# A change to a kernel

A Trainium2 kernel in raw Bass. Each change is traced through the code before it is run; then its result is given, and at the end why.

## The inputs

From the reference program:

~~~python
D_MODEL = 2048
BATCH = 1
SEQ = 256
DEPTH = 2
CHUNK = 64
N_A = DEPTH // 2
N_B = DEPTH - N_A
POOL_WINDOWS = (2, 4, 8, 16)
N_POOL_GROUPS = len(POOL_WINDOWS)
POOL_GC = D_MODEL // N_POOL_GROUPS
HEAD_DIM = 64
N_HEADS = D_MODEL // HEAD_DIM
KV_HEADS = N_HEADS // 8
GROUP = N_HEADS // KV_HEADS
WINDOW = 128
WIN_CHUNKS = WINDOW // CHUNK
ROT_DIM = HEAD_DIM // 4
ROPE_THETA = 500000.0
D_FF = ((8 * D_MODEL // 3 + 255) // 256) * 256
EPS = 1e-5
NEG = -1e30
kernel_name = "yoco_pool_swa_sink_hybrid"
_drawn_inputs = setup_inputs
def setup_inputs(seed: int = 0) -> dict:
    key = jax.random.key(seed)
    ks = jax.random.split(key, 16)
    f32 = jnp.float32
    D, F = D_MODEL, D_FF
    nrm = lambda k, shape, fan: jax.random.normal(k, shape, f32) * (fan ** -0.5)
    gain = lambda k, shape: 1.0 + 0.02 * jax.random.normal(k, shape, f32)
    return {
        "x": jax.random.normal(ks[0], (BATCH, SEQ, D), f32),
        "pool_norm": gain(ks[1], (N_A, D)),
        "pool_w": nrm(ks[2], (N_A, N_POOL_GROUPS, POOL_GC, POOL_GC), POOL_GC),
        "pool_b": 0.02 * jax.random.normal(ks[3], (N_A, N_POOL_GROUPS, POOL_GC), f32),
        "pool_scale": 0.5 + 0.1 * jax.random.normal(ks[4], (N_A, D), f32),
        "kv_norm": gain(ks[5], (D,)),
        "w_kv": nrm(ks[6], (D, 2 * KV_HEADS * HEAD_DIM), D),
        "attn_norm": gain(ks[7], (N_B, D)),
        "w_q": nrm(ks[8], (N_B, D, N_HEADS * HEAD_DIM), D),
        "sinks": jax.random.normal(ks[9], (N_B, N_HEADS), f32),
        "w_o": nrm(ks[10], (N_B, N_HEADS * HEAD_DIM, D), N_HEADS * HEAD_DIM),
        "ffn_norm": gain(ks[11], (DEPTH, D)),
        "w_gate": nrm(ks[12], (DEPTH, D, F), D),
        "w_up": nrm(ks[13], (DEPTH, D, F), D),
        "w_down": nrm(ks[14], (DEPTH, F, D), F),
        "final_norm": gain(ks[15], (D,)),
    }
def setup_inputs(seed=0):
    import zlib
    import numpy as np
    out = dict(_drawn_inputs(seed))
    spreads = {}
    factors = {'pool_norm': 5.41,
     'pool_b': 4.382,
     'kv_norm': 8.0,
     'attn_norm': 8.0,
     'sinks': 8.0,
     'ffn_norm': 2.925,
     'final_norm': 2.751}
    for name, (base, spread) in spreads.items():
        noise = np.random.default_rng([zlib.crc32(name.encode()), seed]).standard_normal(out[name].shape)
        drawn = base * np.exp(spread * noise) if base else spread * noise
        out[name] = __import__('jax').numpy.asarray(drawn.astype(out[name].dtype))
    for name, factor in factors.items():
        out[name] = (out[name] * factor).astype(out[name].dtype)
    return out
~~~

## The kernel

This version passes the check below. Parts that the changes do not touch are left out, as marked.

~~~python
from contextlib import ExitStack
from dataclasses import dataclass
import numpy as np
import concourse.bass as bass
from concourse import mybir
F32 = mybir.dt.float32
F32R = mybir.dt.float32r
ALU = mybir.AluOpType
ACT = mybir.ActivationFunctionType
AX_X = mybir.AxisListType.X
P = 128
D = 2048
S = 256
F = 5632
C = 512
T = S // P
KD = D // P
KF = F // P
NBLK = D // C
NFB = F // C
WINDOWS = (2, 4, 8, 16)
CHUNK = 64
NCH = S // CHUNK
# ... lines 24 to 32 left out
RING = 4
# ... lines 34 to 37 left out
    for k0, a, b in loads:
        out += [(k0, a, 0), (k0 + a, b, a * C)]
    return out
UNITS_D = units_of(LOADS_D)
UNITS_F = units_of(LOADS_F)
UD, UF = len(UNITS_D), len(UNITS_F)
SUM_TURNS = NFB - 2
SUM_UNITS = 19
FORMS = ("B11", "B21", "T1", "T2", "T3", "T4", "B22")
HALF = {"B11": (0, 0), "B21": (0, 2 * C), "T1": (1, 0), "T2": (1, 0), "T3": (0, 0), "T4": (0, 2 * C), "B22": (1, 2 * C)}
# ... lines 48 to 50 left out
class Load:
# ... lines 52 to 55 left out
    ready: int
    first: int
@dataclass
class Unit:
# ... lines 60 to 64 left out
    load: Load
    second: object
    off: int
    opens: tuple
    closes: tuple
class DownPlan:
    def __init__(self, sets, order):
        self.units, self.loads = [], []
        before = [-16 + 2 * (slot + 4) + 2 for slot in range(RING)]
# ... lines 74 to 99 left out
        for key in sorted(needs, key=lambda key: (needs[key][0], key[2])):
# ... lines 101 to 111 left out
            loads[key] = Load(slot, block, k, count[slot], before[slot], needs[key][0])
            self.loads.append(loads[key])
            before[slot] = 1 + max(n for n in needs[key]
                                   if kind == "own" or m == 0 and where[n][1] in ("B11", "B21", "T3", "T4")
                                   or m == 1 and where[n][1] not in ("B11", "B21"))
        self.loads.sort(key=lambda one: (one.ready, one.first, one.slot))
# ... lines 118 to 120 left out
        for n, (pair, form, n_set, m, k) in enumerate(where):
            if form == "own":
                dst = [(pair, m, t) for t in range(T)]
            else:
                dst = [(pair, {"B21": (0, 0), "T4": (0, 1), "B22": (1, 0)}.get(form, form))]
# ... lines 126 to 131 left out
        for n, (pair, form, n_set, m, k) in enumerate(where):
            if form == "own":
                load, second, off = loads[pair, "own", m, k // 4 * 4], None, k % 4 * C
            else:
                slot, off = HALF[form]
                load, second = loads[pair, "sum", slot, 4 * n_set], loads[pair, "sum", 1, 4 * n_set]
            self.units.append(Unit(pair, form, n_set, m, k, load, second, off,
                                   tuple(opened[d] == n for d in banks[n]), tuple(closed[d] == n for d in banks[n])))
        self.steps = (len(self.units) + RING - 1) // RING * RING
    def steps_of(self, n):
        return 1 if n + 1 < len(self.units) else self.steps - n
DOWN = [DownPlan(DOWN_SETS[l], DOWN_ORDER[l]) for l in range(2)]
@dataclass
class Lap:
# ... lines 146 to 150 left out
    def units(self, i=0):
        more = (SUM_UNITS - 16) * SUM_TURNS * self.layers + (DOWN[0].steps - 4 * UF) * self.downs
        return 8 * self.n + (more + i)
    def loads(self, slot):
        more = (-1 if slot < 2 else 1) * SUM_TURNS * self.layers + (DOWN[0].count[slot] - 4 * UF // 8) * self.downs
        return self.n + more
LAP_POOL = Lap(0, 0)
LAP_GU = [Lap(1, 0), Lap(44, 1, 1)]
LAP_GU_END = [Lap(21, 1), Lap(64, 2, 1)]
LAP_DOWN = [Lap(23, 1), Lap(66, 2, 1)]
# ... lines 161 to 168 stand in the diff
P1, P5, P6, P7 = 4, 5, 6, 7
JOB_GU = [4, 39]
JOB_DOWN = [26, 61]
JOB_KV = 30
JOB_Q = 31
# ... lines 174 to 187 left out
def trunk(nc, x, pool_w, pool_rows, pool_scale, w_kv, w_q, w_o, w_gate, w_up, w_down, final_norm,
# ... lines 189 to 198 left out
    with ExitStack() as ctx:
# ... lines 200 to 214 left out
        common = at("common", [P, T, C], F32, o_lo + 4 * (KF - 8) * S)
        s_lo = at("s_lo", [P, 4, 2, P], F32R, o_lo + 4 * (KF - 4) * S)
        s_f = at("s_f", [P, 4, 2, P], F32, o_lo + 4 * (KF - 4) * S)
# ... lines 218 to 220 left out
        raw, _ = place("raw", [P, RING, 4 * C], F32)
# ... lines 222 to 284 left out
        def sem(name):
            return ctx.enter_context(nc.semaphore(name))
        raw_in = [sem(f"raw_in{i}") for i in range(RING)]
        hi_ready = sem("hi_ready")
        unit_ready = sem("unit_ready")
# ... lines 290 to 293 left out
        t_free = [sem(f"t_free{b}") for b in range(2)]
        xt_full = sem("xt_full")
        xt_hi = sem("xt_hi")
        xt_lo = sem("xt_lo")
        quad_full = sem("quad_full")
# ... lines 299 to 304 stand in the diff
        d_sum = sem("d_sum")
        d_copied = sem("d_copied")
        pair_step = sem("pair_step")
        banks_free = sem("banks_free")
        p1_copied = sem("p1_copied")
        common_step = sem("common_step")
        gate_sum = sem("gate_sum")
        sums_free = sem("sums_free")
# ... lines 313 to 361 left out
        def turn_lap(l, j):
            return LAP_GU[l] if j == 0 else LAP_GU_END[l]
        def sum_units(l, j):
            return SUM_UNITS * j + ((LAP_GU[l] + 2).units() - SUM_UNITS)
# ... lines 366 to 386 left out
        def _(sp):
            for t in range(T):
                for half in range(2):
                    cols = slice(half * D // 2, (half + 1) * D // 2)
                    sp.dma_start(h[:, t, cols], x_v[:, t, cols]).then_inc(x_in[2 * t + half], 16)
                if t == 0:
                    sp.dma_start(band[:, 0:1, :], bands[:, 0:1, :]).then_inc(band0_in, 16)
            sp.dma_start(gains[:, :, :], gain_cols).then_inc(gains_in, 16)
            def load(lap, i, w, k0, tiles, col):
                ready = lap.units(2 * i - 2 * RING + 2)
                if not isinstance(ready, int) or ready > 0:
                    sp.wait_ge(unit_ready, ready)
                slot = i % RING
                sp.dma_start(raw[:, slot, 0:tiles * C].rearrange("p (k n) -> p k n", k=tiles),
                             w[:, k0:k0 + tiles, bass.ds(col, C)]).then_inc(raw_in[slot], 16)
            def load_gate_up(l, j):
                for m, w in enumerate((gate_v[l], up_v[l])):
                    for i, (k0, a, b) in enumerate(LOADS_D):
                        load(turn_lap(l, j), 4 * m + i, w, k0, a + b, j * C)
            def load_sum_turn(l, j):
                before = sum_units(l, j)
                for slot, w, i, ready in ((0, gate_v[l], 0, -SUM_UNITS + AT["T4"] + 1),
                                          (1, up_v[l], 0, -SUM_UNITS + AT["B22"] + 1),
                                          (2, gate_v[l], 1, -SUM_UNITS + AT["up", 5] + 1),
                                          (3, gate_v[l], 2, 0),
                                          (2, gate_v[l], 3, AT["gate", 3] + 1),
                                          (3, up_v[l], 1, AT["gate", 5] + 1),
                                          (2, up_v[l], 2, AT["gate", 7] + 1),
                                          (3, up_v[l], 3, AT["up", 3] + 1)):
                    sp.wait_ge(unit_ready, before + ready)
                    sp.dma_start(raw[:, slot, :].rearrange("p (k n) -> p k n", k=4),
                                 w[:, 4 * i:4 * i + 4, bass.ds(j * C, C)]).then_inc(raw_in[slot], 16)
            def load_down(l):
                for one in DOWN[l].loads:
                    sp.wait_ge(unit_ready, LAP_DOWN[l].units(one.ready))
                    sp.dma_start(raw[:, one.slot, :].rearrange("p (k n) -> p k n", k=4),
                                 down_v[l][:, one.k0:one.k0 + 4, one.block * C:(one.block + 1) * C]
                                 ).then_inc(raw_in[one.slot], 16)
            sp.dma_start(raw[:, 0, 0:2 * C].rearrange("p (k n) -> p k n", k=2),
                         pool_v[0][:, 0:2, :]).then_inc(raw_in[0], 16)
            sp.dma_start(band[:, 1:, :], bands[:, 1:, :]).then_inc(band_in, 16)
            sp.dma_start(raw[:, 0, 2 * C:4 * C].rearrange("p (k n) -> p k n", k=2),
                         pool_v[0][:, 2:4, :]).then_inc(half_in, 16)
            for g in range(1, NBLK):
                load(LAP_POOL, g, pool_v[g], 0, 4, 0)
# ... lines 432 to 437 left out
            with sp.Fori(1, NFB - 1) as j:
                load_sum_turn(0, j)
            load_gate_up(0, NFB - 1)
            load_down(0)
            for i, (k0, a, c) in enumerate(LOADS_D):
                load(LAP_KV, i, kv_v, k0, a + c, 0)
            with sp.Fori(0, GROUPS) as g:
                for i, (k0, a, c) in enumerate(LOADS_D):
                    load(LAP_Q + g, i, q_v, k0, a + c, g * C)
            for n in range(0, 16, 2):
                job, i = O_FIRST[n]
                load(LAP_O, n // 2, o_v, 2 * i, 4, job * C)
            with sp.Fori(2, NBLK) as b:
                for i, (k0, a, c) in enumerate(LOADS_D):
                    load(LAP_O + b, i, o_v, k0, a + c, b * C)
            load_gate_up(1, 0)
            with sp.Fori(1, NFB - 1) as j:
                load_sum_turn(1, j)
            load_gate_up(1, NFB - 1)
# ... lines 457 to 466 left out
        def _(ac):
            def round_hi(lap, i, tiles, off, gain=None, k0=0, shift=0):
                if i % 2 == 0:
                    ac.wait_ge(raw_in[(i // 2) % RING], 16 * (lap.loads((i // 2) % RING) + i // 8 + 1))
                used = lap.units(i - RING + 1 + shift)
                if not isinstance(used, int) or used > 0:
                    ac.wait_ge(unit_used, used)
                slot = raw[:, (i // 2) % RING, off:off + tiles * C]
# ... lines 475 to 504 left out
            def quad_move(l, j, n, quad=quad):
                if n == 0:
                    ac.wait_ge(quad_full, NFB * l + j + 1)
# ... lines 508 to 514 left out
            def act_hi(l, j):
                ac.wait_ge(at_full, NFB * l + j + 1)
# ... lines 517 to 541 left out
            def gate_out(l, j):
                job = JOB_GU[l] + 2 * j
                ac.wait_ge(unit_used, turn_lap(l, j).units(UD))
# ... lines 545 to 573 left out
                if i in (1, 5, 7):
                    mix_hi_part((i + 1) // 2 if i == 1 else (i - 1) // 2)
            turn_hi(FILL_POOL, xT_hi, 0, G_FFN0)
            squares(0, 0, 0, hblk)
            def sum_turn(l, j):
                before = sum_units(l, j)
# ... lines 580 to 593 stand in the diff
                        off = UNITS_D[unit[1]][2]
                        if unit == first_of:
                            ac.wait_ge(raw_in[slot], 16 * sum_loads(l, j, slot, nth))
                    nc.scalar.activation(w_hi[:, n % RING, :], raw[:, slot, off:off + 2 * C],
                                         ACT.Copy).then_inc(hi_ready, 1)
# ... lines 599 to 603 left out
                    if n == 10:
                        ac.wait_ge(job_out, 2 * j + JOB_GU[l])
                        nc.scalar.activation(common[:, 0, :], acc[:, P1, :], ACT.Copy).then_inc(p1_copied, 1)
                ac.wait_ge(gate_sum, SUM_TURNS * l + j)
# ... lines 608 to 610 left out
            def gate_up(l, j, first):
                lap = turn_lap(l, j)
                for i in range(2 * UD):
                    k0, tiles, off = UNITS_D[i % UD]
                    round_hi(lap, i, tiles, off, shift=1 if not first and i < SUM_UNITS % RING else 0)
# ... lines 616 to 634 left out
                    if first and i == 14:
                        ac.wait_ge(s_step, 5 * (l + 1))
                        nc.scalar.activation(s_hi[:, :, :, :], s_f[:, :, :, :], ACT.Copy).then_inc(s_rounded, 1)
            def down(l):
                plan, before = DOWN[l], LAP_DOWN[l].units()
                for n, unit in enumerate(plan.units):
                    ac.wait_ge(unit_used, before + n - RING + 1)
                    if n == unit.load.first or unit.form == "B22":
                        ac.wait_ge(raw_in[unit.load.slot], 16 * (LAP_DOWN[l].loads(unit.load.slot) + unit.load.nth))
                    if unit.form[0] == "T":
                        ac.wait_ge(d_sum, 4 * (sets_before(l, unit.pair) + unit.n_set) + int(unit.form[1]))
                    nc.scalar.activation(w_hi[:, n % RING, :], raw[:, unit.load.slot, unit.off:unit.off + 2 * C],
                                         ACT.Copy).then_inc(hi_ready, plan.steps_of(n))
                    if 3 <= n - UP_AT[l] < 11:
                        quad_move(l, NFB - 1, n - UP_AT[l] - 3, last_quad[l])
                    if n == UP_AT[l] + 11:
                        act_hi(l, NFB - 1)
# ... lines 652 to 656 left out
                    for p in range(2):
                        if n == plan.last_sum[p] + 3:
                            ac.wait_ge(unit_used, before + plan.last_sum[p] + 1)
                            if p == 0:
                                ac.wait_ge(at_full, NFB * (l + 1))
# ... lines 662 to 676 left out
            with ac.Fori(1, NFB - 1) as j:
                sum_turn(0, j)
            gate_up(0, NFB - 1, False)
            down(0)
            def exps(item):
# ... lines 682 to 685 left out
                if item >= 2:
                    before, half = (item - 2) // NCH, ((item - 2) % NCH) // 2
                    ac.wait_ge(t_full[e], FILL_G + FILL_Q * before + 1 + half + 1)
# ... lines 689 to 751 left out
            for g in range(GROUPS):
                for i, (k0, tiles, off) in enumerate(UNITS_D):
                    round_hi(LAP_Q + g, i, tiles, off, G_ATTN, k0)
                    if i == 2:
                        ac.wait_ge(unit_used, (LAP_Q + g).units())
# ... lines 757 to 775 left out
            for n, (job, i) in enumerate(O_FIRST):
                k0, tiles, off = UNITS_D[i]
                round_hi(LAP_O, n, tiles, (n % 2) * 2 * C)
                if n == 2:
                    ac.wait_ge(unit_used, LAP_O.units())
# ... lines 781 to 813 left out
        def _(ve):
            def split_lo(lap, i, tiles, off, gain=None, k0=0):
                ve.wait_ge(hi_ready, lap.units(i + 1))
                slot = raw[:, (i // 2) % RING, off:off + tiles * C]
                if gain is None:
                    nc.vector.tensor_tensor(w_lo[:, i % RING, 0:tiles * C], slot,
                                            w_hi[:, i % RING, 0:tiles * C].bitcast(F32),
                                            ALU.subtract).then_inc(unit_ready, 1)
# ... lines 822 to 827 left out
                last.then_inc(unit_ready, 1)
            def lo_of(dst, hi, src, gain, k):
                return nc.vector.scalar_tensor_tensor(out=dst[:, k, :], in0=src, scalar=gains[:, gain, k:k + 1],
                                                      in1=hi[:, k, :].bitcast(F32), op0=ALU.mult,
                                                      op1=ALU.subtract)
            def turn_lo(fill_hi, dst, hi, k, gain=None):
                for b in range(2):
                    ve.wait_ge(t_hi[b], fill_hi + 1)
                    if gain is None:
                        last = nc.vector.tensor_tensor(
                            dst[:, bass.ds(k + 2 * b, 2), :],
                            acc[:, TURN + b, :].rearrange("p (a s) -> p a s", a=2),
                            hi[:, bass.ds(k + 2 * b, 2), :].bitcast(F32), ALU.subtract)
# ... lines 841 to 850 left out
            def pool_out(g):
# ... lines 852 to 858 left out
                for t in range(T):
                    ve.wait_ge(ysc_done, 2 * g + t + 1)
                    last = nc.vector.tensor_tensor(hblk[:, t, :], ysc[:, t, :], h[:, t, g * C:(g + 1) * C],
                                                   ALU.add)
# ... lines 863 to 879 left out
            def x_lo_part(l, c, gain=None):
                ve.wait_ge(xt_hi, TURNED * l + c + 1)
                if gain is None:
                    last = nc.vector.tensor_tensor(xT_lo[:, 4 * c:4 * c + 4, :], xT_f[:, 4 * c:4 * c + 4, :],
                                                   xT_hi[:, 4 * c:4 * c + 4, :].bitcast(F32), ALU.subtract)
# ... lines 885 to 888 left out
            def residual_out(pair, c, used):
                ve.wait_ge(unit_used, used)
                for t in range(T):
                    last = nc.vector.tensor_tensor(h[:, t, c * C:(c + 1) * C], pair_bank(pair, t),
                                                   h[:, t, c * C:(c + 1) * C], ALU.add)
# ... lines 894 to 900 left out
            def up_out(l, j):
                job = JOB_GU[l] + 2 * j + 1
                pair = (JOB_GU[l] + 1) % 2
                ve.wait_ge(unit_used, turn_lap(l, j).units(2 * UD))
# ... lines 905 to 913 left out
            nc.vector.tensor_tensor(vec_r[32:32 + NBLK, :], vecs[:, :], vec_r[0:NBLK, :].bitcast(F32),
                                    ALU.subtract).then_inc(vec_lo, 1)
# ... lines 916 to 959 left out
            def act_lo(l, j):
                ve.wait_ge(at_hi, NFB * l + j + 1)
                nc.vector.tensor_tensor(hT_lo[:, 4 * j:4 * j + 4, :], hT_f[:, 4 * j:4 * j + 4, :],
                                        hT_hi[:, 4 * j:4 * j + 4, :].bitcast(F32), ALU.subtract).then_inc(at_lo, 1)
            def act_sums(l):
                xa = xsum.rearrange("p (h k) (t s) -> p h k t s", h=2, t=T)
                a11, a12, a21, a22 = (xa[:, h, :, t, :] for t in range(T) for h in range(2))
# ... lines 967 to 978 stand in the diff
                                        ALU.subtract).then_inc(sums_free, 1)
            def sum_turn(l, j):
# ... lines 981 to 990 stand in the diff
                        src = raw[:, LOADED[unit[0], unit[1] // 2 * 2][0], off:off + 2 * C]
                    nc.vector.tensor_tensor(w_lo[:, n % RING, :], src, w_hi[:, n % RING, :].bitcast(F32),
# ... lines 993 to 1000 stand in the diff
                        common_out(l, j - 1)
                    elif n == 3:
# ... lines 1003 to 1019 stand in the diff
                        ve.wait_ge(unit_used, before + AT["gate", 7] + 1)
# ... lines 1021 to 1045 stand in the diff
                up = (JOB_GU[l] + 1) % 2
                nc.vector.tensor_tensor(common[:, :, :], acc[:, 2 * up:2 * up + 2, :], common[:, :, :],
                                        ALU.add).then_inc(common_step, 1)
            def common_out(l, j):
                ve.wait_ge(common_step, 4 * (SUM_TURNS * l + j))
                ve.wait_ge(job_out, JOB_GU[l] + 2 * j + 1)
                for t in range(T):
                    last = nc.vector.scalar_tensor_tensor(out=act[:, t, :], in0=common[:, t, :],
# ... lines 1054 to 1056 left out
            def gate_up(l, j, first):
                lap = turn_lap(l, j)
                for i in range(2 * UD):
                    k0, tiles, off = UNITS_D[i % UD]
                    split_lo(lap, i, tiles, off)
# ... lines 1062 to 1070 left out
                    if first and l == 1:
                        if i == 2:
                            residual_out((JOB_O + 3) % 2, 3, LAP_GU[1].units())
# ... lines 1074 to 1091 left out
            def down_sums(l, m):
                c = max(DOWN_SETS[0]) * l + m
                xa = d_x[l][m].rearrange("p (h k) (t s) -> p h k t s", h=2, t=T)
                a11, a12, a21, a22 = (xa[:, h, :, t, :] for t in range(T) for h in range(2))
                f = d_f[l][m]
                if l == 1 and m == 3:
                    ve.wait_ge(at_full, NFB * (l + 1))
                if m == 0:
                    ve.wait_ge(at_lo, NFB * l + max(DOWN_SETS[l]))
                    ve.wait_ge(unit_used, LAP_DOWN[l].units())
                else:
                    ve.wait_ge(d_step, 5 * c)
                nc.vector.tensor_tensor(d_x[l][m][:, :, :], hT_hi[:, 4 * m:4 * m + 4, :].bitcast(F32),
                                        hT_lo[:, 4 * m:4 * m + 4, :].bitcast(F32), ALU.add).then_inc(d_step, 1)
                ve.wait_ge(d_step, 5 * c + 1)
                nc.vector.tensor_tensor(f[:, 0, :, :], a21, a22, ALU.add).then_inc(d_step, 1)
                nc.vector.tensor_tensor(f[:, 2, :, :], a11, a21, ALU.subtract).then_inc(d_step, 1)
                ve.wait_ge(d_step, 5 * c + 2)
                nc.vector.tensor_tensor(f[:, 1, :, :], f[:, 0, :, :], a11, ALU.subtract).then_inc(d_step, 1)
                ve.wait_ge(d_step, 5 * c + 4)
                nc.vector.tensor_tensor(f[:, 3, :, :], a12, f[:, 1, :, :], ALU.subtract).then_inc(d_step, 1)
            def down_sums_lo(l, m):
                ve.wait_ge(d_rounded, max(DOWN_SETS[0]) * l + m + 1)
                nc.vector.tensor_tensor(d_lo[l][m][:, :, :, :], d_f[l][m][:, :, :, :], d_hi[l][m][:, :, :, :].bitcast(F32),
                                        ALU.subtract).then_inc(d_ready, 1)
            def pair_common(l, p, step):
# ... lines 1118 to 1123 left out
                if step == 0:
                    ve.wait_ge(unit_used, LAP_DOWN[l].units(DOWN[l].last_sum[p] + 1))
                    nc.vector.tensor_tensor(h[:, 0, first], acc[:, P1, :], h[:, 0, first], ALU.add).then_inc(pair_step, 1)
                    ve.wait_ge(d_copied, 2 * l + p + 1)
                    nc.vector.tensor_tensor(hblk[:, 0, :], acc[:, P6, :], hblk[:, 0, :], ALU.add).then_inc(pair_step, 1)
                if step == 1:
                    ve.wait_ge(pair_step, c + 2)
                    nc.vector.tensor_tensor(hblk[:, 1, :], acc[:, P7, :], hblk[:, 0, :], ALU.add).then_inc(pair_step, 1)
                    ve.wait_ge(pair_step, c + 3)
                    nc.vector.tensor_tensor(h[:, 1, first], hblk[:, 1, :], h[:, 1, first], ALU.add).then_inc(pair_step, 1)
                if step == 2:
                    ve.wait_ge(pair_step, c + 4)
                    nc.vector.tensor_tensor(hblk[:, :, :], acc[:, P5:P5 + 1, :].to_broadcast([P, T, C]), hblk[:, :, :],
                                            ALU.add).then_inc(banks_free, 1)
                if step == 3:
                    ve.wait_ge(banks_free, 2 * l + p + 1)
                    nc.vector.tensor_tensor(h[:, :, second], hblk[:, :, :], h[:, :, second],
                                            ALU.add).then_inc(pair_step, 4)
            def down_out(l, b):
                used = LAP_DOWN[l].units(DOWN[l].block_end[b // 2][b % 2] + 1)
# ... lines 1144 to 1153 left out
            def down(l):
                plan, before = DOWN[l], LAP_DOWN[l].units()
                due = {}
                for n, unit in enumerate(plan.units):
                    ve.wait_ge(hi_ready, before + n + 1)
                    src = raw[:, unit.load.slot, unit.off:unit.off + 2 * C]
                    nc.vector.tensor_tensor(w_lo[:, n % RING, :], src, w_hi[:, n % RING, :].bitcast(F32),
                                            ALU.subtract).then_inc(unit_ready, plan.steps_of(n))
                    halves = {name: raw[:, slot, off:off + 2 * C] for name, (slot, off) in HALF.items()}
                    if unit.form != "own":
                        c = 4 * (sets_before(l, unit.pair) + unit.n_set)
                    if unit.form == "B11":
                        ve.wait_ge(raw_in[1], 16 * (LAP_DOWN[l].loads(1) + unit.second.nth))
                        nc.vector.tensor_tensor(halves["T1"], halves["T1"], halves["B11"],
                                                ALU.subtract).then_inc(d_sum, 1)
                    if unit.form == "T1":
                        ve.wait_ge(d_sum, c + 1)
                        nc.vector.tensor_tensor(halves["T2"], halves["B22"], halves["T1"],
                                                ALU.subtract).then_inc(d_sum, 1)
                        due[n + 1], due[n + 2] = ("T3", c), ("T4", c)
                    if n in due:
                        form, c = due[n]
                        ve.wait_ge(d_sum, c + 2)
                        if form == "T3":
                            nc.vector.tensor_tensor(halves["T3"], halves["T2"], halves["B11"],
                                                    ALU.subtract).then_inc(d_sum, 1)
                        else:
                            nc.vector.tensor_tensor(halves["T4"], halves["B21"], halves["T2"],
                                                    ALU.subtract).then_inc(d_sum, 1)
# ... lines 1183 to 1210 left out
            def row_stats(item):
# ... lines 1212 to 1222 left out
                nc.vector.tensor_tensor(sinkd[:, e, :], sink[:, heads], nmax[:, e, :],
                                        ALU.add).then_inc(sinkd_ready, 1)
            def normalise(item):
# ... lines 1226 to 1229 left out
                nc.vector.tensor_tensor(den[:, e, :], rsum[:, e, :], esink[:, e, :], ALU.add).then_inc(den_step, 1)
# ... lines 1231 to 1245 left out
            def o_lo_part(g, half):
                for e in range(2):
# ... lines 1248 to 1250 left out
                    nc.vector.tensor_tensor(oT_lo[:, PAIRS * g:PAIRS * (g + 1), cols],
                                            acc[:, WORK + e, 0:PAIRS * CHUNK].rearrange("p (a s) -> p a s", a=PAIRS),
                                            oT_hi[:, PAIRS * g:PAIRS * (g + 1), cols].bitcast(F32),
                                            ALU.subtract).then_inc(v_free[e], 1)
# ... lines 1255 to 1303 left out
            for n, (job, i) in enumerate(O_FIRST):
                k0, tiles, off = UNITS_D[i]
# ... lines 1306 to 1337 left out
            def finish(t, parts, done):
                for n, (cols, bank, used) in enumerate(parts):
# ... lines 1340 to 1342 left out
                    nc.vector.tensor_tensor(hblk[:, t, wide], bank, rest, ALU.add).then_inc(last_step, 1)
# ... lines 1344 to 1370 left out
        def _(te):
            def product(lap, i, at_hi, at_lo, k0, tiles, pair, first, last_unit, tokens=range(T), item=None):
                te.wait_ge(unit_ready, lap.units(i + 1))
# ... lines 1374 to 1453 left out
            def sum_turn(l, j):
                before = sum_units(l, j)
                gate, up = JOB_GU[l] % 2, (JOB_GU[l] + 1) % 2
                first_tok, second_tok = slice(0, P), slice(P, S)
                def sum_product(n, dst, hi, lo, start, stop):
                    te.wait_ge(unit_ready, before + n + 1)
# ... lines 1460 to 1470 left out
                for n, unit in enumerate(SUM_ORDER):
                    if unit == "B11":
                        te.wait_ge(sums_free, j + (SUM_TURNS + 1) * l)
# ... lines 1474 to 1486 left out
                    else:
                        m, u = unit
                        if u == 2:
                            te.wait_ge(job_out, 2 * j + (JOB_GU[l] + (0 if m == "up" else -1)))
                        te.wait_ge(unit_ready, before + n + 1)
# ... lines 1492 to 1504 left out
            def gate_up(l, j, first):
                lap = turn_lap(l, j)
# ... lines 1507 to 1521 left out
            def down(l):
                plan, before = DOWN[l], LAP_DOWN[l].units()
                te.wait_ge(at_lo, NFB * l + NFB - 1)
                asked = set()
                for n, unit in enumerate(plan.units):
# ... lines 1527 to 1537 left out
                    if unit.form == "own":
                        if unit.k0 + 2 > KF - 4:
                            te.wait_ge(at_lo, NFB * (l + 1))
# ... lines 1541 to 1548 left out
                    if unit.form == "B11" and unit.n_set == 0:
                        if p == 0:
                            te.wait_ge(sums_free, (SUM_TURNS + 1) * (l + 1))
# ... lines 1552 to 1555 left out
                    te.wait_ge(unit_ready, before + n + 1)
# ... lines 1557 to 1571 left out
            def down_product(l, n, unit, tokens):
                te.wait_ge(unit_ready, LAP_DOWN[l].units(n + 1))
# ... lines 1574 to 1607 left out
            def scores(g, half, swap):
# ... lines 1609 to 1619 left out
                for a in range(2):
                    for e in range(2):
# ... lines 1622 to 1626 left out
                        col = (2 * par + a) * P
                        last = nc.tensor.matmul(acc[:, WORK + e, col:col + keys],
# ... lines 1629 to 1708 left out
            with te.Fori(1, NFB - 1) as j:
                sum_turn(1, j)
            gate_up(1, NFB - 1, False)
            down(1)
            units = DOWN[1].units
            ends = range(len(units) - RING, len(units))
            for n in ends:
                last = down_product(1, n, units[n], [0])
            last.then_inc(tile0_done, 1)
            tok = slice((T - 1) * P, T * P)
            for part in range(2):
                dst = (pair_bank((JOB_DOWN[1] + NBLK - 1) % 2, T - 1)[:, 0:C // 2], acc[:, TURN, 0:C // 2])[part]
                for n in ends:
                    for kk in range(2):
                        k = units[n].k0 + kk
# ... lines 1724 to 1734 left out
        def _(gp):
            nc.gpsimd.memset(ident[:, :], 0.0).then_inc(ident_ready, 1)
            gp.wait_ge(ident_ready, 1)
# ... lines 1738 to 1740 left out
            for n, row in enumerate((0, 32)):
                gp.wait_ge(ident_ready, 3 + n)
# ... lines 1743 to 1745 left out
            for piece in x_in:
                gp.wait_ge(piece, 16)
            gp.wait_ge(small_in, 32)
            nc.gpsimd.tensor_scalar(nsink[:, :], sink[:, :], -1.0, None, ALU.mult).then_inc(ident_ready, 1)
            def store(job, c):
                gp.wait_ge(job_out, job + 1)
                nc.gpsimd.tensor_copy(h[:, :, bass.ds(c * C, C)], hblk[:, :, :]).then_inc(h_stored, 1)
# ... lines 1753 to 1758 stand in the diff
                    zt = z[:, t, 0:heads * DH].rearrange("p (h d) -> p h d", h=heads)
                    cos = ropes[:, 0, t, :].unsqueeze(1).to_broadcast([P, heads, ROT])
                    sin = ropes[:, 1, t, :].unsqueeze(1).to_broadcast([P, heads, ROT])
                    a, b = rope_a[:, t, 0:heads, :], rope_b[:, t, 0:heads, :]
                    nc.gpsimd.tensor_tensor(a, zt[:, :, 0:ROT], cos, ALU.mult)
                    nc.gpsimd.tensor_tensor(b[:, :, 0:half], zt[:, :, half:ROT], sin[:, :, 0:half], ALU.mult)
                    last = nc.gpsimd.tensor_tensor(b[:, :, half:], zt[:, :, 0:half], sin[:, :, half:], ALU.mult)
                last.then_inc(rope_step, 1)
                gp.wait_ge(rope_step, n + 1)
                for t in range(T):
                    zt = z[:, t, 0:heads * DH].rearrange("p (h d) -> p h d", h=heads)
# ... lines 1770 to 1780 stand in the diff
        for t in range(P):
            for s in range(t, t + w):
                m[t, g, s] = np.float32(1) / np.float32(min(s + 1, w))
                if s < P:
                    m[t, g, BANDW + s] = np.float32(1) / np.float32(w)
# ... lines 1786 to 1795 left out
def kernel(x, pool_norm, pool_w, pool_b, pool_scale, kv_norm, w_kv, attn_norm, w_q, sinks, w_o,
# ... lines 1797 to 1811 left out
    arrays = {n + "_in": np.ascontiguousarray(a) for n, a in arrays.items()}
    nc = bacc.Bacc("TRN2", target_bir_lowering=False, num_devices=1)
    args = {n[:-3]: nc.dram_tensor(n, a.shape, mybir.dt.from_np(a.dtype), kind="ExternalInput").ap()
            for n, a in arrays.items()}
# ... lines 1816 to 1820 left out
~~~

## The check

Each version is built for the chip and then run in the instruction-level simulator with its race detector on. The run must end, and the outputs must be finite and agree with the reference within bounds. A version can fail by a data race, a semaphore race, a deadlock, NaN or inf, wrong values, a read of memory that it has not written, or a refusal by the build. The simulator fills memory that was never written with NaN and refuses most reads of bytes that still belong to an earlier tile.

## Change 1, to the kernel above

~~~diff
--- before.py
+++ after.py
@@ -161,8 +161,9 @@
 LAP_KV = Lap(35, 1, 1)
 LAP_Q = Lap(36, 1, 1)
 LAP_O = Lap(40, 1, 1)
-SUM_ORDER = ["B11", ("gate", 2), ("gate", 3), "B21", ("gate", 4), "T1", ("gate", 5), ("gate", 6), ("gate", 7), "T2",
-             ("up", 2), "T3", "T4", ("up", 3), "B22", ("up", 4), ("up", 5), ("up", 6), ("up", 7)]
+TURN_HALF = {"B11": (0, 0), "B21": (0, 2 * C), "T1": (0, 0), "T2": (0, 0), "T3": (1, 0), "T4": (0, 2 * C), "B22": (1, 2 * C)}
+SUM_ORDER = ["B11", ("gate", 2), ("gate", 3), "B21", ("gate", 4), "T1", ("gate", 5), ("gate", 6), "T3", ("gate", 7), "T2",
+             ("up", 2), ("up", 3), "T4", "B22", ("up", 4), ("up", 5), ("up", 6), ("up", 7)]
 AT = {u: n for n, u in enumerate(SUM_ORDER)}
 LOADED = {("gate", 2): (2, 1), ("gate", 4): (3, 1), ("gate", 6): (2, 2),
           ("up", 2): (3, 2), ("up", 4): (2, 3), ("up", 6): (3, 3)}
@@ -299,6 +300,8 @@
         s_step = sem("s_step")
         s_rounded = sem("s_rounded")
         t_sum = sem("t_sum")
+        t2_in = sem("t2_in")
+        t4_in = sem("t4_in")
         d_step = sem("d_step")
         d_rounded = sem("d_rounded")
         d_ready = sem("d_ready")
@@ -580,14 +583,18 @@
                 for n, unit in enumerate(SUM_ORDER):
                     done = {0: -2, 1: -1, 2: 0, 3: 0}.get(n, n - RING + 1)
                     ac.wait_ge(unit_used, before + done)
-                    if unit in HALF:
-                        slot, off = HALF[unit]
+                    if unit in TURN_HALF:
+                        slot, off = TURN_HALF[unit]
                         if unit == "B11":
                             ac.wait_ge(raw_in[0], 16 * sum_loads(l, j, 0, 1))
                         elif unit == "B22":
                             ac.wait_ge(raw_in[1], 16 * sum_loads(l, j, 1, 1))
-                        elif unit != "B21":
-                            ac.wait_ge(t_sum, 4 * j + (4 * SUM_TURNS * l - 4 + int(unit[1])))
+                        elif unit in ("T1", "T3"):
+                            ac.wait_ge(t_sum, 2 * j + (2 * SUM_TURNS * l - 2 + (1 if unit == "T1" else 2)))
+                        elif unit == "T2":
+                            ac.wait_ge(t2_in, 16 * j + 16 * SUM_TURNS * l)
+                        elif unit == "T4":
+                            ac.wait_ge(t4_in, 16 * j + 16 * SUM_TURNS * l)
                     else:
                         first_of = (unit[0], unit[1] // 2 * 2)
                         slot, nth = LOADED[first_of]
@@ -967,12 +974,12 @@
                 nc.vector.tensor_tensor(xsum[:, :, :], xT_hi[:, 0:4, :].bitcast(F32), xT_lo[:, 0:4, :].bitcast(F32),
                                         ALU.add).then_inc(s_step, 1)
                 ve.wait_ge(s_step, 5 * l + 1)
-                nc.vector.tensor_tensor(s_f[:, 0, :, :], a21, a22, ALU.add).then_inc(s_step, 1)
+                nc.vector.tensor_tensor(s_f[:, 0, :, :], a21, a22, ALU.subtract).then_inc(s_step, 1)
                 nc.vector.tensor_tensor(s_f[:, 2, :, :], a11, a21, ALU.subtract).then_inc(s_step, 1)
                 ve.wait_ge(s_step, 5 * l + 2)
                 nc.vector.tensor_tensor(s_f[:, 1, :, :], s_f[:, 0, :, :], a11, ALU.subtract).then_inc(s_step, 1)
                 ve.wait_ge(s_step, 5 * l + 4)
-                nc.vector.tensor_tensor(s_f[:, 3, :, :], a12, s_f[:, 1, :, :], ALU.subtract).then_inc(s_step, 1)
+                nc.vector.tensor_tensor(s_f[:, 3, :, :], a12, s_f[:, 1, :, :], ALU.add).then_inc(s_step, 1)
             def act_sums_lo(l):
                 ve.wait_ge(s_rounded, l + 1)
                 nc.vector.tensor_tensor(s_lo[:, :, :, :], s_f[:, :, :, :], s_hi[:, :, :, :].bitcast(F32),
@@ -981,10 +988,10 @@
                 before = sum_units(l, j)
                 c = SUM_TURNS * l + j - 1
                 gate, up = JOB_GU[l] % 2, (JOB_GU[l] + 1) % 2
-                halves = {name: raw[:, slot, off:off + 2 * C] for name, (slot, off) in HALF.items()}
+                halves = {name: raw[:, slot, off:off + 2 * C] for name, (slot, off) in TURN_HALF.items()}
                 for n, unit in enumerate(SUM_ORDER):
                     ve.wait_ge(hi_ready, before + n + 1)
-                    if unit in HALF:
+                    if unit in TURN_HALF:
                         src = halves[unit]
                     else:
                         off = UNITS_D[unit[1]][2]
@@ -993,8 +1000,12 @@
                                             ALU.subtract).then_inc(unit_ready, 1)
                     if n == 0:
                         ve.wait_ge(raw_in[1], 16 * sum_loads(l, j, 1, 1))
-                        nc.vector.tensor_tensor(halves["T1"], halves["T1"], halves["B11"],
-                                                ALU.subtract).then_inc(t_sum, 1)
+                        nc.vector.tensor_tensor(halves["T1"], halves["B11"], halves["T3"],
+                                                ALU.add).then_inc(t_sum, 1)
+                    if n == 2:
+                        ve.wait_ge(t_sum, 2 * c + 1)
+                        nc.vector.tensor_tensor(halves["T3"], halves["T3"], halves["B22"],
+                                                ALU.add).then_inc(t_sum, 1)
                     if n == 1 and j > 1:
                         common_up(l, j - 1)
                     if n == 3 and j > 1:
@@ -1003,17 +1014,6 @@
                         up_out(l, j - 1)
                     if n in (4, 5):
                         quad_turn(l, j - 1, n - 4)
-                    if n == 7:
-                        ve.wait_ge(t_sum, 4 * c + 1)
-                        nc.vector.tensor_tensor(halves["T2"], halves["B22"], halves["T1"],
-                                                ALU.subtract).then_inc(t_sum, 1)
-                    if n == 8:
-                        ve.wait_ge(t_sum, 4 * c + 2)
-                        nc.vector.tensor_tensor(halves["T3"], halves["T2"], halves["B11"],
-                                                ALU.subtract).then_inc(t_sum, 1)
-                    if n == 9:
-                        nc.vector.tensor_tensor(halves["T4"], halves["B21"], halves["T2"],
-                                                ALU.subtract).then_inc(t_sum, 1)
                     if n == 14:
                         act_lo(l, j - 1)
                     if n == 12:
@@ -1021,25 +1021,25 @@
                         ve.wait_ge(p1_copied, c + 1)
                         nc.vector.tensor_tensor(act[:, 0, :], pair_bank(gate, 0), common[:, 0, :],
                                                 ALU.add).then_inc(common_step, 1)
-                    if n == 13:
+                    if n == 15:
                         ve.wait_ge(unit_used, before + AT["T2"] + 1)
                         ve.wait_ge(common_step, 4 * c + 1)
                         nc.vector.tensor_tensor(common[:, 0, :], acc[:, P6, :], common[:, 0, :],
                                                 ALU.add).then_inc(common_step, 1)
-                    if n == 15:
+                    if n == 16:
                         ve.wait_ge(unit_used, before + AT["T3"] + 1)
                         ve.wait_ge(common_step, 4 * c + 2)
                         nc.vector.tensor_tensor(common[:, 1, :], acc[:, P7, :], common[:, 0, :],
                                                 ALU.add).then_inc(common_step, 1)
-                    if n == 16:
+                    if n == 17:
                         ve.wait_ge(unit_used, before + AT["T4"] + 1)
                         ve.wait_ge(common_step, 4 * c + 3)
                         nc.vector.tensor_tensor(act[:, 1, :], pair_bank(gate, 1), common[:, 1, :],
                                                 ALU.add).then_inc(gate_sum, 1)
-                    if n == 17:
+                    if n == 18:
                         ve.wait_ge(gate_sum, c + 1)
                         nc.vector.tensor_tensor(common[:, :, :], acc[:, P5:P5 + 1, :].to_broadcast([P, T, C]),
-                                                common[:, :, :], ALU.add).then_inc(sums_free, 1)
+                                                common[:, :, :], ALU.subtract).then_inc(sums_free, 1)
             def common_up(l, j):
                 ve.wait_ge(unit_used, sum_units(l, j + 1))
                 ve.wait_ge(sums_free, (SUM_TURNS + 1) * l + j + 1)
@@ -1753,6 +1753,16 @@
             for g in range(NBLK):
                 gp.wait_ge(mix_full, 2 * g + 2)
                 store(g, g)
+            def turn_sums(l):
+                halves = {name: raw[:, slot, off:off + 2 * C] for name, (slot, off) in TURN_HALF.items()}
+                for j in range(1, NFB - 1):
+                    before, c = sum_units(l, j), SUM_TURNS * l + j - 1
+                    gp.wait_ge(t_sum, 2 * c + 1)
+                    gp.wait_ge(unit_ready, before + AT["T1"] + 1)
+                    gp.dma_start(halves["T2"], halves["B22"], accum_op=ALU.add).then_inc(t2_in, 16)
+                    gp.wait_ge(unit_ready, before + AT["B21"] + 1)
+                    gp.wait_ge(t2_in, 16 * (c + 1))
+                    gp.dma_start(halves["T4"], halves["T2"], accum_op=ALU.add).then_inc(t4_in, 16)
             def rotate(z, heads, n):
                 half = ROT // 2
                 for t in range(T):
@@ -1770,11 +1780,13 @@
                     last = nc.gpsimd.tensor_tensor(zt[:, :, 0:ROT], rope_a[:, t, 0:heads, :],
                                                    rope_b[:, t, 0:heads, :], ALU.add)
                 return last
+            turn_sums(0)
             gp.wait_ge(job_out, JOB_KV + 1)
             rotate(k_dup, HPG, 0).then_inc(kv_ready, 1)
             for g in range(GROUPS):
                 gp.wait_ge(job_out, JOB_Q + g + 1)
                 rotate(q, HPG, g + 1).then_inc(q_ready, 1)
+            turn_sums(1)
 def band_matrices():
     m = np.zeros((P, len(WINDOWS), BANDW + P), np.float32)
     for g, w in enumerate(WINDOWS):
~~~

### Trace

**1. Hunks in order.**
- Constants: `TURN_HALF` puts T1 and T2 at slot 0 offset 0, T3 at slot 1 offset 0, T4 at slot 0 offset 2C and B22 at slot 1 offset 2C. `SUM_ORDER` is permuted.
- Two semaphores are added: `t2_in`, `t4_in`.
- Scalar `sum_turn`: T1/T3 wait on `t_sum`, T2 on `t2_in`, T4 on `t4_in`.
- `act_sums`: two signs change in `s_f`.
- Vector `sum_turn`: T1 is formed at n=0 and T3 at n=2. The T2, T3 and T4 blocks at n=7, 8, 9 go.
- The PSUM combines move to n=15..18, and the P5 combine becomes a subtract.
- GpSimd: `turn_sums(l)` issues two accumulating DMAs per turn, called for l=0 and l=1.

**2. New positions.** B11 0, gate2 1, gate3 2, B21 3, gate4 4, T1 5, gate5 6, gate6 7, T3 8, gate7 9, T2 10, up2 11, up3 12, T4 13, B22 14, up4..up7 15..18. The total is still 19, so `SUM_UNITS` holds. Compared with before, T4 went from 12 to 13, up3 from 13 to 12, and T3 from 11 to 8.

**3. Signs.** Let B12' = -B12, B21' = -B21, a12' = -a12, a22' = -a22 in the old scheme. Then S1' = a21-a22, S4' = -(a12+S2), T1' = -(B11+B12), T2' = B11+B12+B22, T3' = B12+B22, T4' (old form B21'-T2') = -(B21+T2). The products a12'B21' and a22'T4' keep the gate columns positive. The up columns come out negated, and P5' is minus the new P5. `acc[P5] - common` therefore gives the un-negated sum, and adding S4 times B22 completes it. The algebra closes on the printed lines; the PE bank mapping is left out.

**4. Counts.** With c = 9l+j-1, Vector raises `t_sum` to 2c+1 and 2c+2. The Scalar wait `2 * j + (2 * SUM_TURNS * l - 2 + ...)` equals 2c+1 for T1 and 2c+2 for T3. `t2_in` reaches 16(c+1) = 16j+144l, the Scalar wait exactly. For l=0, j=1: 1, 2, 16, 16. For j=5: 9, 10, 80, 80. For l=1, j=9: 35, 36, 288, 288. All agree.

**5. Are the GpSimd DMAs legal and ordered?** The Trainium skill's DMA page ties per-element accumulation to GpSimd, which issues these, with F32 on both sides. The same page warns that an accumulate must wait for any earlier access to its bytes.
- For T2, `unit_ready` at T1+1 means T1 has been rounded and split. B22 was loaded before `t_sum` rose, because Vector waited on `raw_in[1]`.
- For T4, `unit_ready` at B21+1 covers the readers of B21, and `gp.wait_ge(t2_in, 16 * (c + 1))` covers the T2 source.
- Scalar waits for the full 16 of each before reading.

Inside one turn these accesses are ordered.

**6. Does T1's in-place write destroy B11 too early?** At n=0 Vector has passed `hi_ready` for B11, so Scalar's read is complete, and Vector's own split precedes the in-place add in its FIFO. No later unit needs raw B11, since T3 is now B12+B22 instead of T2-B11. The n=2 add waits `t_sum` 2c+1 before overwriting B12. Scalar's read of B11 and the T1 add's read of B12 are covered.

**7. Do the PSUM combines still follow their producers?** n=15 waits for T2's `unit_used`, n=16 for T3's, n=17 for T4's, n=18 for `gate_sum`. The `common_step` chain 4c+1, 4c+2, 4c+3 is kept. The highest product demanded before a split is T4 (13) at n=17, so no wait points ahead of Vector's own progress.

**8. Slot reuse between turns.** `load_sum_turn` asks slot 0 for `-SUM_UNITS + AT["T4"] + 1`, which follows the new index: previous start + 14. Slot 1 uses B22 (+15) and slot 2 up5 (+17). The later four waits are +3, +7, +10 and +13, each after the two units using that slot. Entering at j=1, slot 0's last user in the 16-unit lap is its unit 9, needing before-6; the wait is before-5. These reuses are safe.

**9. Slot reuse after the last turn.** The next loads come from `load_gate_up(0, NFB - 1)`, through `load`, whose guard is `ready = lap.units(2 * i - 2 * RING + 2)`. This does not use `AT`. NFB = 11, so SUM_TURNS = 9.
- `LAP_GU_END[0] = Lap(21, 1)` starts at 8·21 + 3·9 = 195.
- `LAP_GU[0] = Lap(1, 0)`, so `sum_units(0, 1)` = 8·3 = 24, and j=9 starts at 24+152 = 176. It ends at 195, consistent.
- For i=0 the guard is 195-6 = 189 = 176+13, so units 0..12 have been split.

Under the old order T4 was unit 12, exactly covered. Now unit 12 is up3 and T4 is unit 13. Does anything else hold that load back? The SP instruction before it is the last of `load_sum_turn(0, 9)`, which waits `AT["up", 3] + 1` = 13, again 189. No printed line in between waits for T4, `t4_in` or 190.

**10. What the early load touches.** `slot = i % RING` = 0, and the DMA writes `raw[:, 0, 0:tiles * C]`. Eight units of at most 2C cover the 16 k-tiles, so each is two tiles and the load is the full four, including offset 2C. T4 is read there by Scalar at n=13 and by Vector's split, whose `unit_ready` increment is the 190th. The GpSimd T4 accumulation reads offset 0 and writes offset 2C of the same slot, with only `t2_in` and B21 before it. At 189 neither the rounding nor the split of T4 is ordered before the SP write. Vector's split of T4 comes after the increment to 189 on its own queue, so the SP write and that read are unordered on every schedule.

**11. Other guards on the same lap.** i=1 gives 195-4 = 191 = before+15, covering B22 at 14. i=2 gives 193 = before+17, covering up5 at 16. i=3 gives 195. Only slot 0 is exposed. Layer 1 repeats it with `LAP_GU_END[1]`.

**12. Weighing.** No deadlock was found: GpSimd reaches `turn_sums(0)` after the pool stores, and its waits depend on `t_sum`, its own `t2_in` and units 5 and 3. Semaphore counts and algebra agree. The first fault forecast is the slot 0 reload for the closing gate/up turn of layer 0, overwriting T4's half while it may still be read. Wrong values could follow, but the race detector should report the unordered access first.

Verdict before the run: it fails with a data race (chance of passing: 4 in 100).

### Result

The version failed with a data race.

~~~text
RaceCondition: Single-core race (core 0)
WRITE(raw_62) without proper synchronization with prior op READ(raw_62) that updates t4_in to 144, but this WRITE only waited on t4_in >= 128. Both are SDMA packets (numbered per (queue, engine) ring, over the whole run, in the order their producers registered them): prior is packets on SWDGE queue 0 (qPoolDynamic) engines 0,1,2,3,4,5,6,7,8,9,10,11,12,13,14,15 (#17 on engine 0); current is packets on HWDGE queue of SP (qSPDynamicHW) engines 0,1,2,3,4,5,6,7,8,9,10,11,12,13,14,15 (#95 on engine 0): different DMA queues, and nothing but a waited semaphore orders packets across queues. Remedy: wai [cut]
Prior Instruction I-10818 :  PL DMACopy wait:S[t2_in]>=144 out=[dt.float32@raw_62_set+1024:[[8192, 128], [1, 1024]]] in=[dt.float32@raw_62_set:[[8192, 128], [1, 1024]]] queue=qPoolDynamic mode=Copy oob_is_err=True cce_op=AluOpType.add single_packet=False ant_dge_precooked=False  update:S[t4_in]+=16
Current Instruction I-229 :  SP DMACopy wait:S[unit_ready]>=189 out=[dt.float32@raw_62_set:[[8192, 128], [512, 4], [1, 512]]] in=[dt.float32@w_gate_in_set+5120:[[5632, 128], [720896, 4], [1, 512]]] queue=qSPDynamicHW mode=Copy oob_is_err=True cce_op=AluOpType.bypass single_packet=False ant_dge_precooked=True  update:S[raw_in0]+=16
~~~

## Trying a fix

Steps 9 and 10 found it: I-229 is the closing turn's slot 0 load, let go at `unit_ready` 189; I-10818 is turn 9's T4 accumulate, raising `t4_in` to 144. The load must wait for T4's split, 190. `load_gate_up` covers both layers.

~~~diff
--- before.py
+++ after.py
@@ -404,4 +404,6 @@
                              w[:, k0:k0 + tiles, bass.ds(col, C)]).then_inc(raw_in[slot], 16)
             def load_gate_up(l, j):
+                if j > 0:
+                    sp.wait_ge(unit_ready, sum_units(l, j - 1) + AT["T4"] + 1)
                 for m, w in enumerate((gate_v[l], up_v[l])):
                     for i, (k0, a, b) in enumerate(LOADS_D):
~~~

For layer 0 the added wait is 176 + 14 = 190, for layer 1 it is 547 + 14 plus the down offset. Vector's split of T4 follows Scalar's rounding, which waited for the full `t4_in`, so both reads and the accumulate precede the reload. Unit 13 needs no closing load, so no deadlock is expected. The remaining risk is a later fault: left-out PSUM flags on the Tensor side, or values that the signs leave wrong. Chance of passing: 82 in 100.

The patched version passed the check.

The pass confirms that waiting for 190 removes the reported race, with values within bounds; the patched version was not run on a chip. The patch cures the fault. It gives up the overlap of the closing slot 0 load with T4's rounding and split. The old wait for 189 stays but no longer decides. The `ready` line in `load` is another place to mend. Layer 1's half of the patch was not tested alone.

## Why change 1 failed

Only a waited semaphore orders packets on different DMA queues; the message states it, and the Trainium skill's DMA page agrees that nothing else does. The split that supplies the patched count follows Scalar's rounding, which waits for the accumulate's full count. Before the change, T4 at position 12 protected the same load line.

A chip can be harmed (not run): the load may overwrite T2 during the accumulate, or the accumulate may write into fresh weights.

The trace in hindsight. The forecast was right, and steps 9 and 10 decided it. Step 10 named the reported accumulate and that it "reads offset 0". Step 12 stressed "T4's half"; the T2 half, the accumulate's input, is rewritten too, and the message does not say which half its READ covers. Step 10's full four-tile load leaned on the left-out `LOADS_D`; the message's `[512, 4]` settles it. Step 3's bank mapping was left out of print, but the patched version's pass, with the arithmetic unchanged, supports the signs in the simulator. The race that step 11 expects in layer 1 was never reported, since the failing run stopped in layer 0; the patched version covers it, as its wait applies for any `j > 0`.

To carry over. When units in a pipelined order are permuted, recompute every buffer-reuse wait, including those in the following phase that use fixed offsets instead of the order table, and include any new DMA that reads or writes the slot.
